# Reschedule of the first projection pairs of the deferred-norm stages: second pair in its own PSUM banks, the rstd broadcast moved inside a unit, and the Vector, Scalar and Pool orders changed to match

A Trainium2 kernel in raw Bass, reviewed for correctness before it was run.

## The reference

~~~python
import jax
import jax.numpy as jnp
from jax import lax
import numpy as np
D_MODEL = 1024
BATCH = 1
SEQ = 512
DEPTH = 2
RET_HEADS = 4
RET_DK = 128
RET_DV = 256
RET_CHUNK = 128
SWA_Q_HEADS = 16
SWA_KV_HEADS = 2
SWA_HEAD_DIM = 64
WINDOW = 128
SWA_BLOCK = 128
D_FF = 2816
ROPE_THETA = 10000.0
NORM_EPS = 1e-6
MAX_POS_OFFSET = 1024
N_MOD = 9
RET_QK_WIDTH = RET_HEADS * RET_DK
RET_V_WIDTH = RET_HEADS * RET_DV
SWA_Q_WIDTH = SWA_Q_HEADS * SWA_HEAD_DIM
SWA_KV_WIDTH = SWA_KV_HEADS * SWA_HEAD_DIM
IN_SPLITS = (RET_QK_WIDTH, RET_QK_WIDTH, RET_V_WIDTH, RET_V_WIDTH, SWA_Q_WIDTH, SWA_KV_WIDTH, SWA_KV_WIDTH, D_MODEL, D_MODEL)
IN_COLS = sum(IN_SPLITS)
kernel_name = 'hybrid_retention_swa_macaron_adaln'
def rmsnorm(x, gain):
    xf = x.astype(jnp.float32)
    y = xf * lax.rsqrt(jnp.mean(xf * xf, axis=-1, keepdims=True) + NORM_EPS)
    return (y * gain.astype(jnp.float32)).astype(x.dtype)
def modulate(h, shift, scale):
    return h * (1 + scale[:, None, :]) + shift[:, None, :]
def swiglu(h, w_up, w_down):
    gate, up = jnp.split(h @ w_up, 2, axis=-1)
    return (jax.nn.silu(gate) * up) @ w_down
def rope_tables(positions, dim):
    inv_freq = 1.0 / (ROPE_THETA ** (jnp.arange(0, dim, 2, dtype=jnp.float32) / dim))
    ang = positions.astype(jnp.float32)[..., None] * inv_freq
    return jnp.cos(ang), jnp.sin(ang)
def apply_rope(x, cos, sin):
    xf = x.astype(jnp.float32)
    x1, x2 = jnp.split(xf, 2, axis=-1)
    c = cos[:, :, None, :]
    s = sin[:, :, None, :]
    return jnp.concatenate([x1 * c - x2 * s, x2 * c + x1 * s], axis=-1).astype(x.dtype)
def head_groupnorm(y):
    mu = jnp.mean(y, axis=-1, keepdims=True)
    var = jnp.mean(jnp.square(y - mu), axis=-1, keepdims=True)
    return (y - mu) * lax.rsqrt(var + NORM_EPS)
def chunkwise_retention(q, k, v):
    B, T, H, dk = q.shape
    dv = v.shape[-1]
    C = RET_CHUNK
    N = T // C
    f32 = jnp.float32
    log_gamma = jnp.log1p(-(2.0 ** (-5.0 - jnp.arange(H, dtype=f32))))
    qc = (q.astype(f32) * (dk ** -0.5)).reshape(B, N, C, H, dk)
    kc = k.astype(f32).reshape(B, N, C, H, dk)
    vc = v.astype(f32).reshape(B, N, C, H, dv)
    idx = jnp.arange(C, dtype=f32)
    rel = idx[:, None] - idx[None, :]
    decay_intra = jnp.where(rel[None] >= 0,
                            jnp.exp(jnp.maximum(rel, 0.0)[None] * log_gamma[:, None, None]),
                            0.0)
    scores = jnp.einsum('bnihd,bnjhd->bnhij', qc, kc) * decay_intra[None, None]
    intra = jnp.einsum('bnhij,bnjhe->bnihe', scores, vc)
    zeta = jnp.exp((C - 1 - idx)[None, :] * log_gamma[:, None])
    xi = jnp.exp((idx + 1)[None, :] * log_gamma[:, None])
    chunk_kv = jnp.einsum('bnjhd,hj,bnjhe->nbhde', kc, zeta, vc)
    gamma_chunk = jnp.exp(C * log_gamma)[None, :, None, None]
    def step(state, kv_n):
        return state * gamma_chunk + kv_n, state
    _, prev_states = lax.scan(step, jnp.zeros((B, H, dk, dv), f32), chunk_kv)
    cross = jnp.einsum('bnihd,nbhde,hi->bnihe', qc, prev_states, xi)
    return (intra + cross).reshape(B, T, H, dv)
def sliding_window_gqa_sinks(q, k, v, sinks):
    B, T, Hq, d = q.shape
    Hkv = k.shape[2]
    G = Hq // Hkv
    C = SWA_BLOCK
    N = T // C
    qb = q.reshape(B, N, C, Hkv, G, d)
    kb = k.reshape(B, N, C, Hkv, d)
    vb = v.reshape(B, N, C, Hkv, d)
    pad = jnp.zeros_like(kb[:, :1])
    k2 = jnp.concatenate([jnp.concatenate([pad, kb[:, :-1]], axis=1), kb], axis=2)
    v2 = jnp.concatenate([jnp.concatenate([pad, vb[:, :-1]], axis=1), vb], axis=2)
    scores = jnp.einsum('bnikgd,bnjkd->bkgnij', qb, k2).astype(jnp.float32) * (d ** -0.5)
    qi = jnp.arange(C)[:, None] + C
    kj = jnp.arange(2 * C)[None, :]
    rel = qi - kj
    band = (rel >= 0) & (rel < WINDOW)
    blk_valid = (jnp.arange(N)[:, None, None] > 0) | (kj >= C)[None]
    mask = band[None] & blk_valid
    scores = jnp.where(mask, scores, -jnp.inf)
    sink = jnp.broadcast_to(sinks.astype(jnp.float32).reshape(Hkv, G)[None, :, :, None, None, None],
                            scores.shape[:-1] + (1,))
    logits = jnp.concatenate([scores, sink], axis=-1)
    m = jnp.max(logits, axis=-1, keepdims=True)
    p = jnp.exp(logits - m)
    probs = p[..., :-1] / jnp.sum(p, axis=-1, keepdims=True)
    out = jnp.einsum('bkgnij,bnjkd->bnikgd', probs.astype(v.dtype), v2)
    return out.reshape(B, T, Hq * d)
def hybrid_mixer(h, cos_r, sin_r, cos_s, sin_s, w_in, sinks, w_branch_ret, w_branch_swa, w_out):
    B, T, _ = h.shape
    offsets = np.cumsum(IN_SPLITS)[:-1]
    rq, rk, rv, rg, sq, sk, sv, gate_r, gate_s = jnp.split(h @ w_in, offsets, axis=-1)
    rq = apply_rope(rq.reshape(B, T, RET_HEADS, RET_DK), cos_r, sin_r)
    rk = apply_rope(rk.reshape(B, T, RET_HEADS, RET_DK), cos_r, sin_r)
    ret = chunkwise_retention(rq, rk, rv.reshape(B, T, RET_HEADS, RET_DV))
    ret = head_groupnorm(ret).reshape(B, T, RET_V_WIDTH).astype(h.dtype)
    ret = jax.nn.silu(rg) * ret
    branch_ret = ret @ w_branch_ret
    sq = apply_rope(sq.reshape(B, T, SWA_Q_HEADS, SWA_HEAD_DIM), cos_s, sin_s)
    sk = apply_rope(sk.reshape(B, T, SWA_KV_HEADS, SWA_HEAD_DIM), cos_s, sin_s)
    sv = sv.reshape(B, T, SWA_KV_HEADS, SWA_HEAD_DIM)
    branch_swa = sliding_window_gqa_sinks(sq, sk, sv, sinks) @ w_branch_swa
    merged = jax.nn.sigmoid(gate_r) * branch_ret + jax.nn.sigmoid(gate_s) * branch_swa
    return merged @ w_out
def setup_inputs(seed: int = 0) -> dict:
    key = jax.random.key(seed)
    ks = jax.random.split(key, 20)
    f32 = jnp.float32
    def dense(k, shape, fan_in, mult=1.0):
        return jax.random.normal(k, shape, f32) * (mult * fan_in ** -0.5)
    def gains(k, shape):
        return 1.0 + 0.05 * jax.random.normal(k, shape, f32)
    x = jax.random.normal(ks[0], (BATCH, SEQ, D_MODEL), f32)
    c = jax.random.normal(ks[1], (BATCH, D_MODEL), f32)
    offset = jax.random.randint(ks[2], (BATCH, 1), 0, MAX_POS_OFFSET, dtype=jnp.int32)
    positions = (offset + jnp.arange(SEQ, dtype=jnp.int32)[None, :]).astype(jnp.int32)
    return {
        'x': x,
        'c': c,
        'positions': positions,
        'norm_ffn1': gains(ks[3], (DEPTH, D_MODEL)),
        'norm_mix': gains(ks[4], (DEPTH, D_MODEL)),
        'norm_ffn2': gains(ks[5], (DEPTH, D_MODEL)),
        'final_norm': gains(ks[6], (D_MODEL,)),
        'w_ada': dense(ks[7], (DEPTH, D_MODEL, N_MOD * D_MODEL), D_MODEL, 0.5),
        'b_ada': 0.02 * jax.random.normal(ks[8], (DEPTH, N_MOD * D_MODEL), f32),
        'ffn1_w_up': dense(ks[9], (DEPTH, D_MODEL, 2 * D_FF), D_MODEL),
        'ffn1_w_down': dense(ks[10], (DEPTH, D_FF, D_MODEL), D_FF),
        'ffn2_w_up': dense(ks[11], (DEPTH, D_MODEL, 2 * D_FF), D_MODEL),
        'ffn2_w_down': dense(ks[12], (DEPTH, D_FF, D_MODEL), D_FF),
        'w_in': dense(ks[13], (DEPTH, D_MODEL, IN_COLS), D_MODEL),
        'sinks': jax.random.normal(ks[14], (DEPTH, SWA_Q_HEADS), f32),
        'w_branch_ret': dense(ks[15], (DEPTH, RET_V_WIDTH, D_MODEL), RET_V_WIDTH),
        'w_branch_swa': dense(ks[16], (DEPTH, SWA_Q_WIDTH, D_MODEL), SWA_Q_WIDTH),
        'w_out': dense(ks[17], (DEPTH, D_MODEL, D_MODEL), D_MODEL),
    }
def reference(x, c, positions, norm_ffn1, norm_mix, norm_ffn2, final_norm, w_ada, b_ada,
              ffn1_w_up, ffn1_w_down, ffn2_w_up, ffn2_w_down, w_in, sinks,
              w_branch_ret, w_branch_swa, w_out):
    cos_r, sin_r = rope_tables(positions, RET_DK)
    cos_s, sin_s = rope_tables(positions, SWA_HEAD_DIM)
    c_act = jax.nn.silu(c)
    for l in range(DEPTH):
        mod = c_act @ w_ada[l] + b_ada[l]
        sh1, sc1, g1, sh2, sc2, g2, sh3, sc3, g3 = jnp.split(mod, N_MOD, axis=-1)
        h = modulate(rmsnorm(x, norm_ffn1[l]), sh1, sc1)
        x = x + 0.5 * g1[:, None, :] * swiglu(h, ffn1_w_up[l], ffn1_w_down[l])
        h = modulate(rmsnorm(x, norm_mix[l]), sh2, sc2)
        x = x + g2[:, None, :] * hybrid_mixer(h, cos_r, sin_r, cos_s, sin_s, w_in[l], sinks[l],
                                              w_branch_ret[l], w_branch_swa[l], w_out[l])
        h = modulate(rmsnorm(x, norm_ffn2[l]), sh3, sc3)
        x = x + 0.5 * g3[:, None, :] * swiglu(h, ffn2_w_up[l], ffn2_w_down[l])
    return rmsnorm(x, final_norm)
_drawn_inputs = setup_inputs
def setup_inputs(seed=0):
    import zlib
    import numpy as np
    out = dict(_drawn_inputs(seed))
    spreads = {}
    factors = {'norm_ffn1': 5.276, 'norm_mix': 3.673, 'norm_ffn2': 5.129, 'sinks': 38.052}
    for name, (base, spread) in spreads.items():
        noise = np.random.default_rng([zlib.crc32(name.encode()), seed]).standard_normal(out[name].shape)
        drawn = base * np.exp(spread * noise) if base else spread * noise
        out[name] = jnp.asarray(drawn.astype(out[name].dtype))
    for name, factor in factors.items():
        out[name] = (out[name] * factor).astype(out[name].dtype)
    return out
~~~

## The kernel before

This version passed the check below.

Parts that the change does not touch are left out, as marked.

~~~python
import numpy as np
import concourse.bass as bass
from concourse import mybir
from contextlib import ExitStack, contextmanager
D, T, DEPTH, P = 1024, 512, 2, 128
FF = 2816
KT = D // P
TT = T // P
FT = FF // P
HALF = FT // 2
RH, DV = 4, 256
QH, HD = 16, 64
EPS = 1e-6
MOD_TILES = 9 * KT
RQ, RK, RG, SQ, SK, SV, GR, GS = 0, 4, 16, 24, 32, 33, 34, 42
RV_COL = 1024
UP_UNIT, DOWN_UNIT = KT * P, HALF * P
HALF_PAIRS = HALF + KT // 2
FFN_PAIRS = 2 * HALF_PAIRS
V_PAIRS = 4
KV_PAIR = FFN_PAIRS
V0 = KV_PAIR + 1
# ... lines 23 to 27 left out
LAYER_PAIRS = FFN2 + FFN_PAIRS
UNGATED = V_PAIRS
LAYER_GATED = LAYER_PAIRS - UNGATED
JOBS, FIRST_JOBS = 36, 8
SCALE_PE, SHIFT_PE, FIRST_BUFS = 6, 4, 9
ACT_COPIES, FIRST_AHEAD = (5, 6, 7), 3
HALF_JOBS = (JOBS - FIRST_JOBS) // 2
GATE_JOBS, MIX_JOBS = HALF - 2, HALF + 4
FOLDS = 4
LAYER_SPLITS = 4 * KT
LAYER_ROPES = 1 + 4 * RH
LAYER_SIDES = 1 + 6 * RH
ADDED = KT - 2
H_IN_A = 2 * KT - HALF
LAYER_SHIFTS = 10
LAYER_USED = 2 + (KT - 1) + 2
LAG = 3
LAYER_STEPS, FIRST_PAIR_STEPS = 142, 13
TWO_PI = 6.283185307179586
RET_BLOCKS = ((0,), (1, 3), (2,))
RET_PARTS = len(RET_BLOCKS)
RET_AT = {0: (0, 0), 1: (1, 0), 3: (1, T - P), 2: (0, 0)}
C1 = 6.28125
C2 = float(np.float32(TWO_PI - C1).view(np.uint32) & 0xFFFFF000)
C2 = float(np.array(int(C2), np.uint32).view(np.float32))
C3 = float(np.float32(TWO_PI - C1 - C2))
ROUND = 12582912.0
MASKED = -1e30
K_ID, K_COL = 0, P
K_FOLD = K_COL + 8
K_DECAY = K_FOLD + P
K_MASK = K_DECAY + RH * T
K_ALL = K_MASK + 2 * T
# ... lines 61 to 83 left out
def decoder(nc, x, c, positions, norm_ffn1, norm_mix, norm_ffn2, final_norm, w_ada, b_ada,
# ... lines 85 to 87 left out
    ACT, ALU, AX = mybir.ActivationFunctionType, mybir.AluOpType, mybir.AxisListType
    ctx = ExitStack()
    with ctx:
        def sb(name, shape, dtype):
            return ctx.enter_context(nc.sbuf_tensor("sb_" + name, shape, dtype))
        def sem(name):
            return ctx.enter_context(nc.semaphore(name))
        XV = sb("x_or_values", [P, KT, T], F)
# ... lines 96 to 100 left out
        K = sb("consts", [P, K_ALL], F)
# ... lines 102 to 145 left out
        V = XV[:, :, :].rearrange("p (h e) t -> p h (e t)", h=RH).rearrange("p h (t e) -> p h t e", e=DV)
# ... lines 147 to 149 left out
        rs_t, rs_v = sm[:, 16:32], sm[:, 32:48]
        smax, neg_m, sink_d, row_sum, exp_sink, rden = (
            [sm[:, 48 + 8 * n + 4 * s:52 + 8 * n + 4 * s] for s in range(2)] for n in range(6))
        neg_mean = sm[:, 96:112]
        ssq = sm[:, 116:116 + TT]
        shift_col = sm[:, 112:116]
        pA = [ctx.enter_context(nc.psum_tensor(f"ps_proj{s}", [P, T], F)) for s in range(2)]
        pM = ctx.enter_context(nc.psum_tensor("ps_mid", [P, 4, T], F))
        pO = ctx.enter_context(nc.psum_tensor("ps_o", [P, T], F))
        pS = ctx.enter_context(nc.psum_tensor("ps_small", [P, T], F))
        last_banks = [pA[0], pA[1], pO, pS]
        pC, pU = pM[:, 3, :], pM[:, 2, 0:4]
        x_spill = nc.dram_tensor("x_spill", [P, KT * T], F, kind="Internal").ap()
        const_in, vec_in, x_in, tables_in = sem("const_in"), sem("vec_in"), sem("x_in"), sem("tables_in")
        landed = [sem("landed0"), sem("landed1")]
        hi_ready, lo_ready = sem("hi_ready"), sem("lo_ready")
        unit_done = sem("unit_done")
        bank_free = [sem("bank_free0"), sem("bank_free1")]
        first_in = [sem(f"first_in{n}") for n in range(2 * KT)]
        first_used, first_step, scale_sum, shift_sum_done, scale_col, scale_mod, first_col, first_mod = (
            sem(n) for n in ("first_used", "first_step", "scale_sum", "shift_sum_done", "scale_col", "scale_mod", "first_col", "first_mod"))
        c_ps, ssq_done, xt_act, xn_done = sem("c_ps"), sem("ssq_done"), sem("xt_act"), sem("xn_done")
        ada_in, ada_used, ada_step = [sem("ada_in0"), sem("ada_in1")], sem("ada_used"), sem("ada_step")
        ada_turn, ada_part_done = sem("ada_turn"), sem("ada_part_done")
        ada_fold, mod_done = sem("ada_fold"), sem("mod_done")
# ... lines 175 to 203 left out
        class Steps:
            def __init__(self, eng, own):
                self.eng, self.sem, self.base, self.n, self.made = eng, own, 0, 0, 0
            def mark(self, ins):
                ins.then_inc(self.sem, 1)
                self.n += 1
# ... lines 210 to 229 left out
        GATE_FOLD, MIX_FOLD, REST_FOLD, NEXT_FOLD = 0, 1, 2, 3
        NORM_SPLIT = {"ffn1": 0, "mix": KT, "ret": 2 * KT, "ffn2": 3 * KT}
        NORM_NO = {"ffn1": 0, "mix": 1, "ret": 2, "ffn2": 3}
        MOD_COL = {"ffn1": 0, "mix": 3 * KT, "ffn2": 6 * KT}
        GAIN_COL = {"ffn1": 8, "mix": 24, "ffn2": 40, "final": 56}
        FFN = (("ffn1", 0), ("ffn2", FFN2))
        STAGE = {"ffn1": 0, "mix": 1, "ffn2": 2}
        SHIFT_NO = {"ffn1": 0, "mix": 4, "ffn2": 6}
        USED_NO = {"ffn1": 0, "mix": 2, "ffn2": KT + 1}
        SHIFT_FOLD = {"mix": MIX_FOLD, "ffn2": MIX_FOLD}
        def stage_no(l, name):
            return 3 * l + STAGE[name]
        def shift_no(l, name):
            return LAYER_SHIFTS * l + SHIFT_NO[name]
        def normalised(name, k):
            if name != "mix" and k < H_IN_A:
                return Ahi[:, HALF + k, :], Alo[:, HALF + k, :]
            return Hhi[:, k, :], Hlo[:, k, :]
        def in_next_layer(eng, l, f, work):
            if f == 0:
                work()
            else:
                with eng.If(l < DEPTH - 1):
                    work()
        def in_last_layer(eng, l, work):
            with eng.If(l > DEPTH - 2):
                work()
# ... lines 257 to 272 left out
        def _(sp):
# ... lines 274 to 310 left out
            with sp.Fori(0, DEPTH) as l:
# ... lines 312 to 335 left out
                for first, end in ((0, 4), (4, KT)):
# ... lines 337 to 339 left out
                    if first == 0:
                        sp.wait_ge(split_lo, LAYER_SPLITS * l + NORM_SPLIT["ffn2"])
                        sp.wait_ge(x_out, 16 * (l + 1))
                        sp.dma_start(XV[:, :, :].rearrange("p k t -> p (k t)"), x_spill).then_inc(x_back, 16)
# ... lines 344 to 354 left out
        def _(pool):
# ... lines 356 to 362 left out
            angles(pool, st, 0, cos_r[:, :], sin_r[:, :], angle_tmp).then_inc(ang_done_r, 1)
            pool.wait_ge(ang_done_r, 1)
            angles(pool, st, 2, cos_s[:, :], sin_s[:, :], angle_tmp).then_inc(ang_done_s, 1)
            def add_squares(no, k):
                pool.wait_ge(sq_ready, KT * no + k + 1)
                if k > 1:
                    pool.wait_ge(sq_used, ADDED * no + k - 1)
                pool.sem_inc(carrier["pool"], 1)
                pool.tensor_tensor(square_sum, square_sum, squares[:, k % 2, :], ALU.add).then_inc(sq_used, 1)
            def shift_products(l, name, b, p, ready, value, between=lambda: None):
                pool.wait_ge(ready, value)
                pool.sem_inc(carrier["pool"], 1)
                for s in range(2):
                    if s:
                        between()
                    no, acc = shift_no(l, name) + 2 * p + s, shift_acc[2 * p + s]
                    if not isinstance(no, int) or no > 0:
                        pool.wait_ge(shift_made, no)
                    pool.wait_ge(landed[s], 16 * (b + p + 1))
                    pool.sem_inc(carrier["pool"], 1)
                    shift = mod[:, MOD_COL[name]:MOD_COL[name] + KT].unsqueeze(2).broadcast_to([P, KT, P])
                    pool.tensor_tensor(shift_tmp.rearrange("p (k c) -> p k c", c=P), raw[s][:, 0:UP_UNIT].rearrange("p (k c) -> p k c", c=P),
                                       shift, ALU.mult).then_inc(shift_read, 1)
                    pool.wait_ge(shift_read, no + 1)
                    pool.sem_inc(carrier["pool"], 1)
# ... lines 388 to 434 left out
        def _(act):
# ... lines 436 to 442 left out
            act.wait_ge(c_ps, 1)
            act.activation(c_act[:, :], pO[:, 0:KT], ACT.Silu).then_inc(c_done, 1)
            def split_weights(b, s, n):
                act.wait_ge(landed[s], 16 * (b + 1))
# ... lines 447 to 462 left out
            def copy_x(k):
                act.wait_ge(xt_ps, k + 1)
                act.activation(XV[:, k, :], pA[k % 2][:, :], ACT.Copy).then_inc(xt_act, 1)
            def load_job(l, q):
                for s in range(2):
# ... lines 468 to 480 left out
            def norm_hi(l, name, k, b):
                act.wait_ge(t_ready, LAYER_SPLITS * l + NORM_SPLIT[name] + k + 1)
                first = 0 if name == "mix" else H_IN_A
                if k == KT - 1:
# ... lines 485 to 489 left out
            def copy_row(l, name):
                act.wait_ge(rb_ready, 4 * l + NORM_NO[name] + 1)
                act.wait_ge(t_ready, LAYER_SPLITS * l + NORM_SPLIT[name] + 2)
                act.activation(rstd_row, pO[:, :], ACT.Copy).then_inc(row_ready, 1)
            def first_pairs(l, f, load):
                name, first = FFN[f]
                b0, g0, a0 = pair_no(l, first), gated_no(l, first), FT * (2 * l + f)
                def gate(p):
                    act.wait_ge(scaled, 4 * l + 2 * f + p + 1)
                    act.wait_ge(bank_free[1], g0 + p + 1)
                    act.activation(side, work, ACT.Silu, bias=shift_col[:, 2 * p:2 * p + 1]).then_inc(bank_free[0], 1)
                def rest(p):
                    act.wait_ge(bank_free[1], g0 + p + 2)
                    act.activation(Ahi[:, p, :], work, ACT.Copy).then_inc(act_hi, 1)
                def hi(*ks):
                    for k in ks:
                        norm_hi(l, name, k, b0 + 1)
                split_weights(b0 + 1, 0, UP_UNIT)
                hi(0)
                copy_row(l, name)
                hi(1)
                gate(0)
                hi(2)
                split_weights(b0 + 1, 1, UP_UNIT)
                hi(3)
                rest(0)
                hi(4)
                split_weights(b0 + 2, 0, UP_UNIT)
                load()
                gate(1)
                hi(5, 6, 7)
                split_weights(b0 + 2, 1, UP_UNIT)
                rest(1)
            def ffn(l, f):
                name, first = FFN[f]
                for half in range(2):
                    b0, g0 = pair_no(l, first + half * HALF_PAIRS), gated_no(l, first + half * HALF_PAIRS)
                    a0 = FT * (2 * l + f) + HALF * half
                    q0 = FIRST_JOBS + HALF_JOBS * half
                    def up(i, n_next, load=None):
                        b, g = b0 + i, g0 + i
                        act.wait_ge(unit_done, 2 * b + 3)
                        act.wait_ge(bank_free[1], g + 1)
                        act.activation(side, pA[0][:, :], ACT.Silu).then_inc(bank_free[0], 1)
                        split_weights(b + 1, 0, n_next)
                        if load:
                            load(l, i)
                        split_weights(b + 1, 1, n_next)
                        act.wait_ge(bank_free[1], g + 2)
                        act.activation(Ahi[:, i, :], work, ACT.Copy).then_inc(act_hi, 1)
                    if half == 0:
                        if f:
# ... lines 542 to 595 left out
            def probs_out(no):
                act.wait_ge(pt_ps, 2 * no + 1)
                act.activation(probs_t[:, 0:T], pM[:, 2, :], ACT.Copy).then_inc(pt_act, 1)
            def swa_out(no, tile):
                act.wait_ge(o_ps, no + 1)
                act.activation(Ahi[:, KT + tile, :], pO[:, :], ACT.Copy).then_inc(o_hi, 1)
            def ret_hi(l, k):
                act.wait_ge(t_ready, LAYER_SPLITS * l + NORM_SPLIT["ret"] + k + 1)
                act.activation(Ahi[:, k, :], tbuf[0], ACT.Copy).then_inc(split_hi, 1)
            act.wait_ge(x_in, 16)
# ... lines 606 to 620 left out
            with act.Fori(0, DEPTH) as l:
                ffn(l, 0)
                b = pair_no(l, KV_PAIR)
                def hi(*ks):
                    for k in ks:
                        norm_hi(l, "mix", k, b)
# ... lines 627 to 740 left out
                ffn(l, 1)
            act.wait_ge(rstd_ready, 4 * DEPTH + 1)
            for n in range(TT):
                act.wait_ge(y_last, n + 1)
                act.activation(out_tok[:, n, T:2 * T], last_banks[n][:, :], ACT.Copy, scale=rstd[:, n:n + 1]).then_inc(o_last, 1)
        @block.vector
        def _(dve):
# ... lines 748 to 791 left out
            def rstd_of(n, scale, ready, value, last_scale=None, sums=None):
# ... lines 793 to 807 left out
                for op in chain[:-1]:
                    st.mark(op())
                    st.wait()
                chain[-1]().then_inc(rstd_ready, 1)
            def gain_of(l, name, no):
                at = MOD_COL[name]
# ... lines 814 to 819 left out
            def norm_tile(l, name, k):
                if k >= 3:
                    dve.wait_ge(split_lo, LAYER_SPLITS * l + NORM_SPLIT[name] + k - 2)
                dve.scalar_tensor_tensor(tbuf[k % 3], pO[:, :] if k < 2 else rstd_row, gain[:, k:k + 1], XV[:, k, :],
                                         ALU.mult, ALU.mult).then_inc(t_ready, 1)
            def norm_lo(l, name, k):
                hi, lo = normalised(name, k)
                at = MOD_COL[name]
                dve.wait_ge(split_hi, LAYER_SPLITS * l + NORM_SPLIT[name] + k + 1)
                dve.scalar_tensor_tensor(lo, tbuf[k % 3], mod[:, at + k:at + k + 1], hi.bitcast(F),
                                         ALU.add, ALU.subtract).then_inc(split_lo, 1)
            def copy_shifts(l, name, p):
                dve.wait_ge(shift_ps, shift_no(l, name) // 2 + p + 1)
                dve.tensor_copy(shift_col[:, 2 * p:2 * p + 2], pU[:, 2 * p:2 * p + 2]).then_inc(shift_cols, 1)
            def first_pairs(l, f):
                name, first = FFN[f]
                b0, g0, a0 = pair_no(l, first), gated_no(l, first), FT * (2 * l + f)
                def gate(p):
                    dve.wait_ge(unit_done, 2 * (b0 + p) + 3)
                    dve.wait_ge(row_ready, stage_no(l, name) + 1)
                    dve.wait_ge(act_lo, a0 + p + 1)
                    dve.tensor_tensor(work, pA[0][:, :], rstd_row, ALU.mult).then_inc(scaled, 1)
                def value(p):
                    dve.wait_ge(unit_done, 2 * (b0 + p) + 4)
                    dve.wait_ge(bank_free[0], g0 + p + 2)
                    dve.wait_ge(shift_cols, shift_no(l, name) // 2 + p + 1)
                    st.mark(dve.tensor_tensor(work, pA[1][:, :], rstd_row, ALU.mult))
                    st.wait()
                    dve.scalar_tensor_tensor(work, work, shift_col[:, 2 * p + 1:2 * p + 2], side, ALU.add, ALU.mult).then_inc(bank_free[1], 1)
                def rest(p):
                    dve.wait_ge(act_hi, a0 + p + 1)
                    dve.tensor_tensor(Alo[:, p, :], work, Ahi[:, p, :].bitcast(F), ALU.subtract).then_inc(act_lo, 1)
                def tile(k):
                    norm_tile(l, name, k)
                def lo(k):
                    norm_lo(l, name, k)
                rstd_of(TT, 1.0 / D, ss_ready, stage_no(l, name) + 1)
                dve.wait_ge(rb_ready, 4 * l + NORM_NO[name] + 1)
                tile(0)
                copy_shifts(l, name, 0)
                tile(1)
                lo(0)
                split_weights(b0 + 1, 0, UP_UNIT, shift_no(l, name) + 2)
                gate(0)
                tile(2)
                lo(1)
                value(0)
                split_weights(b0 + 1, 1, UP_UNIT, shift_no(l, name) + 2)
                tile(3)
                rest(0)
                lo(2)
                tile(4)
                lo(3)
                copy_shifts(l, name, 1)
                gate(1)
                lo(4)
                split_weights(b0 + 2, 0, UP_UNIT)
                tile(5)
                tile(6)
                lo(5)
                tile(7)
                lo(6)
                lo(7)
                value(1)
                split_weights(b0 + 2, 1, UP_UNIT)
                rest(1)
            def add_gated(s, g, b, m):
                dve.wait_ge(unit_done, 2 * b + s + 3)
                dve.scalar_tensor_tensor(XV[:, m, :], pA[s][:, :], half_gate[:, bass.ds(m, 1)], XV[:, m, :],
                                         ALU.mult, ALU.add).then_inc(bank_free[s], 1)
            def halve_gate(l, name):
                at = MOD_COL[name] + 2 * KT
                dve.wait_ge(mod_done, fold_no(l, {"ffn1": GATE_FOLD, "mix": MIX_FOLD, "ffn2": REST_FOLD}[name]) + 2)
                st.mark(dve.tensor_scalar(half_gate[:, :], mod[:, at:at + KT], 0.5, None, ALU.mult))
                st.wait()
                dve.sem_inc(carrier["dve"], 1)
            def ffn(l, f):
                name, first = FFN[f]
                for half in range(2):
# ... lines 899 to 901 left out
                    def up(i, n_next, jobs=None):
# ... lines 903 to 906 left out
                        dve.wait_ge(act_lo, a0 + i + 1)
                        dve.tensor_tensor(work, side, pA[1][:, :], ALU.mult).then_inc(bank_free[1], 1)
                        split_weights(b + 1, 1, n_next)
                        dve.wait_ge(act_hi, a0 + i + 1)
                        dve.tensor_tensor(Alo[:, i, :], work, Ahi[:, i, :].bitcast(F), ALU.subtract).then_inc(act_lo, 1)
                        if jobs:
                            jobs(i)
# ... lines 914 to 1016 left out
            def probs_out(no):
                dve.wait_ge(pt_ps, 2 * no + 2)
                dve.tensor_copy(probs_t[:, T:2 * T], pM[:, 3, :]).then_inc(pt_dve, 1)
            def swa_out(no, tile):
                dve.wait_ge(o_hi, no + 1)
                dve.tensor_tensor(Alo[:, KT + tile, :], pO[:, :], Ahi[:, KT + tile, :].bitcast(F), ALU.subtract).then_inc(o_done, 1)
            def first_sum(n, acc, tile, done):
                col = c_act[:, n % KT:n % KT + 1]
# ... lines 1025 to 1036 left out
            def x_normed(k):
                if k in ACT_COPIES:
                    dve.wait_ge(xt_act, ACT_COPIES.index(k) + 1)
                else:
                    dve.wait_ge(xt_done, k + 1)
                dve.wait_ge(rb_ready, 1)
                dve.tensor_tensor(xn[:, k, :], XV[:, k, :], pO[:, :], ALU.mult).then_inc(xn_done, 1)
            def first_columns(rows, n, at, bank, done, col):
                dve.wait_ge(first_used, done)
                diag = first_diag[:, 0:n * P].rearrange("p (m c) -> p m c", c=P)
# ... lines 1047 to 1056 left out
            for k in range(KT - len(ACT_COPIES)):
                dve.wait_ge(xt_ps, k + 1)
                dve.tensor_copy(XV[:, k, :], pA[k % 2][:, :]).then_inc(xt_done, 1)
            rstd_of(TT, 1.0 / D, ssq_done, TT, sums=ssq)
            for k in range(FIRST_AHEAD, KT):
# ... lines 1062 to 1066 left out
            dve.wait_ge(cols_done, 1)
            first_columns(pM[:, 2:4, :].rearrange("p a t -> p (a t)")[:, 0:SCALE_PE * P], SCALE_PE, KT, pA[0], KT, scale_col).then_inc(scale_mod, 1)
            dve.wait_ge(scale_mod, 1)
            gain_of(0, "ffn1", 0)
# ... lines 1071 to 1079 left out
            dve.wait_ge(first_col, 1)
            dve.tensor_tensor(mod[:, 0:KT - SHIFT_PE], pA[1][:, 0:KT - SHIFT_PE], vcols[:, 64:64 + KT - SHIFT_PE], ALU.add).then_inc(first_mod, 1)
            st.wait()
            st.mark(dve.reduce_sum(first_red[:, 0:SHIFT_PE], diag, AX.X))
# ... lines 1084 to 1086 left out
            for k in range(KT):
                hi, lo = normalised("ffn1", k)
                dve.wait_ge(split_hi, k + 1)
                dve.scalar_tensor_tensor(lo, xn[:, k, :], mod[:, k:k + 1], hi.bitcast(F), ALU.add, ALU.subtract).then_inc(split_lo, 1)
            dve.wait_ge(tables_in, 32)
            st.mark(dve.tensor_scalar(sink[:, :], sink[:, :], -1.0, None, ALU.mult))
            st.wait()
            dve.sem_inc(dve_step, FIRST_PAIR_STEPS)
            with st.loop(0, DEPTH, LAYER_STEPS) as l:
                ffn(l, 0)
                b, g = pair_no(l, KV_PAIR), gated_no(l, KV_PAIR)
                def tile(k):
                    norm_tile(l, "mix", k)
                def lo(k):
                    norm_lo(l, "mix", k)
                def scaled_unit(s, to):
                    dve.wait_ge(unit_done, 2 * b + s + 3)
                    dve.tensor_tensor(to, pA[s][:, :], rstd_row, ALU.mult).then_inc(bank_free[s], 1)
                rstd_of(TT, 1.0 / D, ss_ready, stage_no(l, "mix") + 1)
                dve.wait_ge(rb_ready, 4 * l + NORM_NO["mix"] + 1)
                tile(0)
                copy_shifts(l, "mix", 0)
                tile(1)
                lo(0)
                split_weights(b + 1, 0, UP_UNIT)
                dve.wait_ge(row_ready, stage_no(l, "mix") + 1)
                scaled_unit(0, rq)
                rest = FIRST_JOBS + GATE_JOBS + MIX_JOBS
                ada_store(fold_no(l, REST_FOLD), rest, JOBS - rest, MOD_TILES * l + 2 * rest)
                tile(2)
                lo(1)
                scaled_unit(1, rk)
                tile(3)
                lo(2)
                split_weights(b + 1, 1, UP_UNIT)
                tile(4)
                lo(3)
# ... lines 1124 to 1164 left out
                def middle(i):
# ... lines 1166 to 1169 left out
                    def retention_gate(n):
                        dve.wait_ge(swapped, side0 + 4 + n + 1)
                        dve.scalar_tensor_tensor(silu_g[:, n, :], side, 1.0, pA[n][:, :], ALU.add, ALU.mult).then_inc(bank_free[n], 1)
                    normalise(h0, 0)
                    retention_rope(0, rq)
# ... lines 1175 to 1199 left out
                def tail(i, next_head):
# ... lines 1201 to 1212 left out
                    for e in range(2):
                        dve.wait_ge(ysq, 2 * n0 + e + 1)
                        dve.tensor_tensor(XV[:, 2 * i + e, :], pM[:, 2 + e, :], silu_g[:, e, :], ALU.mult).then_inc(y_free, 1)
                def first_maxima(i):
                    maxima(4 * numbers(i)[3], l, i, 0, 0, 0)
# ... lines 1218 to 1228 left out
                def swa_gate(j, s, middle=lambda: None):
# ... lines 1230 to 1234 left out
                    dve.wait_ge(unit_done, 2 * b + 4)
                    dve.scalar_tensor_tensor(merged_ret[:, m, :], side, 1.0, pA[1][:, :], ALU.add, ALU.mult).then_inc(bank_free[1], 1)
                    split_weights(b + 1, 1, UP_UNIT)
                    middle()
                    dve.wait_ge(rb_ready, 4 * l + 3)
                    dve.wait_ge(split_lo, q)
                    dve.tensor_tensor(tbuf[0], XV[:, m, :], pM[:, bass.ds(j, 1), :].rearrange("p a t -> p (a t)"), ALU.mult).then_inc(t_ready, 1)
                    dve.wait_ge(split_hi, q + 1)
                    dve.tensor_tensor(Alo[:, m, :], tbuf[0], Ahi[:, m, :].bitcast(F), ALU.subtract).then_inc(split_lo, 1)
                swa_gate(0, 0, lambda: rstd_of(TT * RH, 1.0 / DV, var_ps, RH * (l + 1), 0.5))
                swa_gate(0, 1)
# ... lines 1246 to 1248 left out
                with st.loop(0, KT, 0) as m:
# ... lines 1250 to 1253 left out
                    dve.wait_ge(mg_lo, KT * l + m + 1)
                    dve.scalar_tensor_tensor(work, side, 1.0, pA[1][:, :], ALU.add, ALU.mult).then_inc(bank_free[1], 1)
                    dve.wait_ge(bank_free[1], g + 2)
                    dve.tensor_tensor(work, work, merged_ret[:, m, :], ALU.add).then_inc(mg_ready, 1)
                    split_weights(b + 1, 1, UP_UNIT)
                    dve.wait_ge(mg_hi, KT * l + m + 1)
                    dve.tensor_tensor(Alo[:, KT + m, :], work, Ahi[:, KT + m, :].bitcast(F), ALU.subtract).then_inc(mg_lo, 1)
                dve.wait_ge(x_back, 16 * (l + 1))
                halve_gate(l, "mix")
# ... lines 1263 to 1273 left out
            rstd_of(TT, 1.0 / D, ss_ready, 3 * DEPTH + 1)
            dve.wait_ge(rstd_ready, 4 * DEPTH + 1)
            for n in range(TT):
                dve.wait_ge(y_first, n + 1)
                dve.tensor_scalar(out_tok[:, n, 0:T], pM[:, n, :], rstd[:, n:n + 1], None, ALU.mult).then_inc(o_first, 1)
        @block.tensor
        def _(pe):
            pe.sem_inc(unit_done, 2)
            pe.sem_inc(y_ps, 1)
            pe.wait_ge(const_in, 16 * 2)
            pe.transpose(pO[:, 0:KT], vec_rows[0:KT, 0, :], ident[0:KT, 0:KT]).then_inc(c_ps, 1)
            pe.wait_ge(c_done, 1)
            def first_rows(n, rows):
# ... lines 1287 to 1310 left out
            def sum_squares(no):
# ... lines 1312 to 1319 left out
                last.then_inc(ss_ready, 1)
            def product(bank, s, k, hi, lo, first, last):
                w = slice(P * k, P * (k + 1))
                pe.matmul(bank, Whi[s][:, w], hi, start=first, stop=False)
                pe.matmul(bank, Whi[s][:, w], lo, start=False, stop=False)
                return pe.matmul(bank, Wlo[s][:, w], hi, start=False, stop=last)
            def h_tile(k):
                return Hhi[:, k, :], Hlo[:, k, :]
            def a_tile(k):
                return Ahi[:, k, :], Alo[:, k, :]
            def start_unit(b, g, s):
                pe.wait_ge(lo_ready, 2 * b + s + 3)
                pe.wait_ge(bank_free[s], g + 1)
            def unit(b, g, s, tiles, at=0, n=KT, waits={}, used=(), after={}):
                start_unit(b, g, s)
                for k in range(n):
                    if k in waits:
                        pe.wait_ge(*waits[k])
                    last = product(pA[s][:, :], s, k, *tiles(at + k), k == 0, k == n - 1)
                    if k in used:
                        last.then_inc(h_used, 1)
                    if k in after:
                        after[k]()
                last.then_inc(unit_done, 1)
            def shift_sums(l, name, p):
                pe.wait_ge(shift_made, shift_no(l, name) + 2 * p + 2)
                for n in (2 * p, 2 * p + 1):
                    last = pe.matmul(pU[:, n:n + 1], shift_acc[n], ones, start=True, stop=True)
                last.then_inc(shift_ps, 1)
            def first_pair(l, name, b, g, used=(), between=lambda: None):
                no = stage_no(l, name)
                unit(b, g, 0, h_tile, waits={k: (gx_lo, KT * no + k + 1) for k in range(KT)}, after={2: lambda: sum_squares(no)})
                shift_sums(l, name, 0)
                spread_rstd(4 * l + NORM_NO[name], pO, 0).then_inc(rb_ready, 1)
                between()
                unit(b, g, 1, h_tile, used=used)
            def fold_jobs(fold, end, slot, n):
                pe.wait_ge(ada_part_done, end)
                pe.matmul(pC[:, 0:8 * n], fold_rows, ada_part[:, 8 * slot:8 * (slot + n)], start=True, stop=True).then_inc(ada_fold, 1)
            def spread_rstd(no, bank, at):
                pe.wait_ge(rstd_ready, no + 1)
                for t in range(TT):
                    last = pe.matmul(bank[:, P * t:P * (t + 1)], rstd[:, at + t:at + t + 1].broadcast_to([P, P]), ident,
                                     start=True, stop=True)
                return last
            def first_columns(bank, n, acc):
                for m in range(n):
                    last = pe.matmul(bank[:, m:m + 1], acc[:, P * m:P * (m + 1)], ones, start=True, stop=True)
# ... lines 1368 to 1371 left out
            for k in range(FIRST_AHEAD, KT):
                first_rows(k, scale_rows)
                if k == FIRST_AHEAD:
                    spread_rstd(0, pO, 0).then_inc(rb_ready, 1)
            pe.wait_ge(scale_sum, 1)
            pe.wait_ge(xt_act, len(ACT_COPIES))
            first_columns(pA[0], KT - SCALE_PE, scale_acc).then_inc(scale_col, 1)
            for k in range(KT):
                first_rows(KT + k, ((pM[:, 1, :], SHIFT_PE * P, (KT - SHIFT_PE) * P),))
            idle(1)
            pe.wait_ge(shift_sum_done, 1)
            first_columns(pA[1], KT - SHIFT_PE, shift_sum).then_inc(first_col, 1)
            idle(2)
            def ffn(l, f):
                name, first = FFN[f]
                for half in range(2):
                    b0, g0 = pair_no(l, first + half * HALF_PAIRS), gated_no(l, first + half * HALF_PAIRS)
                    a0 = FT * (2 * l + f) + HALF * half
                    q0 = FIRST_JOBS + HALF_JOBS * half
                    def tile(k):
                        return normalised(name, k)
                    def deferred_pairs():
                        first_pair(l, name, b0, g0)
                        unit(b0 + 1, g0 + 1, 0, h_tile)
                        shift_sums(l, name, 1)
                        unit(b0 + 1, g0 + 1, 1, h_tile, used=range(H_IN_A, KT - 1))
                    def pair_by_tile():
                        for s in range(2):
                            start_unit(b0, g0, s)
                        for k in range(KT + LAG):
                            if k < KT:
                                pe.wait_ge(split_lo, k + 1)
                                last = product(pA[0][:, :], 0, k, *tile(k), k == 0, k == KT - 1)
                                if k == KT - 1:
                                    last.then_inc(unit_done, 1)
                            if k >= LAG:
                                last = product(pA[1][:, :], 1, k - LAG, *tile(k - LAG), k == LAG, k == KT + LAG - 1)
                        last.then_inc(unit_done, 1)
                    if half == 0:
                        if f:
                            deferred_pairs()
                        else:
                            with pe.If(l > 0):
                                deferred_pairs()
                            with pe.If(l < 1):
                                pair_by_tile()
                                for s in range(2):
                                    unit(b0 + 1, g0 + 1, s, tile)
                        for s in range(2):
                            unit(b0 + 2, g0 + 2, s, tile, waits={k: (split_lo, LAYER_SPLITS * l + NORM_SPLIT[name] + k + 1) for k in range(KT)})
                    with pe.Fori(0 if half else 3, HALF) as i:
                        for s in range(2):
                            unit(b0 + i, g0 + i, s, tile)
                    def down(j, between=lambda: None):
                        for s in range(2):
                            unit(b0 + HALF + j, g0 + HALF + j, s, a_tile, 0, HALF,
                                 {0: (act_lo, a0 + HALF), HALF - 1: (act_lo, a0 + HALF + 1)})
                            if s == 0:
                                between()
                    def fold_next():
                        with pe.If(l < DEPTH - 1):
                            fold_jobs(fold_no(l, NEXT_FOLD), job_no(l, JOBS + FIRST_JOBS), 0, FIRST_JOBS)
# ... lines 1434 to 1470 left out
            with pe.Fori(0, DEPTH) as l:
                ffn(l, 0)
                rest = GATE_JOBS + MIX_JOBS
                first_pair(l, "mix", pair_no(l, KV_PAIR), gated_no(l, KV_PAIR), range(KT - 1),
                           lambda: fold_jobs(fold_no(l, REST_FOLD), job_no(l, JOBS), rest, JOBS - FIRST_JOBS - rest))
                pe.wait_ge(shift_cols, shift_no(l, "mix") // 2 + 1)
                for j in range(2 * V_PAIRS):
                    b, s = pair_no(l, V0 + j // 2), j % 2
# ... lines 1479 to 1484 left out
                    for t in range(TT):
# ... lines 1486 to 1489 left out
                        for kk in range(2):
                            k = 2 * (j % 4) + kk
                            if j < 4 and t == 0:
                                pe.wait_ge(split_lo, LAYER_SPLITS * l + NORM_SPLIT["mix"] + k + 1)
                            w, tok = slice(T * kk, T * (kk + 1)), slice(P * t, P * (t + 1))
                            pe.matmul(pM[:, t, :], Hhi[:, k, tok], Whi[s][:, w], start=(k == 0), stop=False)
# ... lines 1496 to 1619 left out
_INS = ['x', 'c', 'positions', 'norm_ffn1', 'norm_mix', 'norm_ffn2', 'final_norm', 'w_ada', 'b_ada',
        'ffn1_w_up', 'ffn1_w_down', 'ffn2_w_up', 'ffn2_w_down', 'w_in', 'sinks', 'w_branch_ret',
        'w_branch_swa', 'w_out']
def kernel(**inputs):
# ... lines 1624 to 1628 left out
    args = [nc.dram_tensor(n, a.shape, mybir.dt.from_np(a.dtype), kind="ExternalInput").ap() for n, a in arrays.items()]
    args.append(nc.dram_tensor("out_0", (1, T, D), mybir.dt.float32, kind="ExternalOutput").ap())
# ... lines 1631 to 1634 left out
~~~

## The change

The change keeps TensorE busy while the norm of a stage is still being finished. The second deferred pair of each FFN goes to `pM[:, 0, :]` and `pM[:, 1, :]`, so it need not wait until the first pair is evacuated from `pA`, and the third pair reuses `pA` once the first is free. The rstd broadcast is issued inside the second unit, after k = 2. Weight splits come earlier on the vector and scalar engines, and Pool's second shift products wait until rstd is ready.

~~~diff
--- before.py
+++ after.py
@@ -40,9 +40,9 @@
 ADDED = KT - 2
 H_IN_A = 2 * KT - HALF
 LAYER_SHIFTS = 10
 LAYER_USED = 2 + (KT - 1) + 2
-LAG = 3
+LAG, SPREAD_AT = 3, 2
 LAYER_STEPS, FIRST_PAIR_STEPS = 142, 13
 TWO_PI = 6.283185307179586
 RET_BLOCKS = ((0,), (1, 3), (2,))
 RET_PARTS = len(RET_BLOCKS)
@@ -158,8 +158,9 @@
         pO = ctx.enter_context(nc.psum_tensor("ps_o", [P, T], F))
         pS = ctx.enter_context(nc.psum_tensor("ps_small", [P, T], F))
         last_banks = [pA[0], pA[1], pO, pS]
         pC, pU = pM[:, 3, :], pM[:, 2, 0:4]
+        pair_banks = [pA, [pM[:, 0, :], pM[:, 1, :]]]
         x_spill = nc.dram_tensor("x_spill", [P, KT * T], F, kind="Internal").ap()
         const_in, vec_in, x_in, tables_in = sem("const_in"), sem("vec_in"), sem("x_in"), sem("tables_in")
         landed = [sem("landed0"), sem("landed1")]
         hi_ready, lo_ready = sem("hi_ready"), sem("lo_ready")
@@ -371,8 +372,11 @@
                 pool.tensor_tensor(square_sum, square_sum, squares[:, k % 2, :], ALU.add).then_inc(sq_used, 1)
             def shift_products(l, name, b, p, ready, value, between=lambda: None):
                 pool.wait_ge(ready, value)
                 pool.sem_inc(carrier["pool"], 1)
+                if p:
+                    pool.wait_ge(rstd_ready, 4 * l + NORM_NO[name] + 1)
+                    pool.sem_inc(carrier["pool"], 1)
                 for s in range(2):
                     if s:
                         between()
                     no, acc = shift_no(l, name) + 2 * p + s, shift_acc[2 * p + s]
@@ -507,18 +511,18 @@
                 split_weights(b0 + 1, 0, UP_UNIT)
                 hi(0)
                 copy_row(l, name)
                 hi(1)
+                split_weights(b0 + 1, 1, UP_UNIT)
+                hi(2)
                 gate(0)
-                hi(2)
-                split_weights(b0 + 1, 1, UP_UNIT)
                 hi(3)
                 rest(0)
                 hi(4)
                 split_weights(b0 + 2, 0, UP_UNIT)
                 load()
+                hi(5, 6, 7)
                 gate(1)
-                hi(5, 6, 7)
                 split_weights(b0 + 2, 1, UP_UNIT)
                 rest(1)
             def ffn(l, f):
                 name, first = FFN[f]
@@ -835,16 +839,15 @@
                 name, first = FFN[f]
                 b0, g0, a0 = pair_no(l, first), gated_no(l, first), FT * (2 * l + f)
                 def gate(p):
                     dve.wait_ge(unit_done, 2 * (b0 + p) + 3)
-                    dve.wait_ge(row_ready, stage_no(l, name) + 1)
                     dve.wait_ge(act_lo, a0 + p + 1)
-                    dve.tensor_tensor(work, pA[0][:, :], rstd_row, ALU.mult).then_inc(scaled, 1)
+                    dve.tensor_tensor(work, pair_banks[p][0][:, :], rstd_row, ALU.mult).then_inc(scaled, 1)
                 def value(p):
                     dve.wait_ge(unit_done, 2 * (b0 + p) + 4)
                     dve.wait_ge(bank_free[0], g0 + p + 2)
                     dve.wait_ge(shift_cols, shift_no(l, name) // 2 + p + 1)
-                    st.mark(dve.tensor_tensor(work, pA[1][:, :], rstd_row, ALU.mult))
+                    st.mark(dve.tensor_tensor(work, pair_banks[p][1][:, :], rstd_row, ALU.mult))
                     st.wait()
                     dve.scalar_tensor_tensor(work, work, shift_col[:, 2 * p + 1:2 * p + 2], side, ALU.add, ALU.mult).then_inc(bank_free[1], 1)
                 def rest(p):
                     dve.wait_ge(act_hi, a0 + p + 1)
@@ -853,36 +856,37 @@
                     norm_tile(l, name, k)
                 def lo(k):
                     norm_lo(l, name, k)
                 rstd_of(TT, 1.0 / D, ss_ready, stage_no(l, name) + 1)
+                split_weights(b0 + 1, 0, UP_UNIT, shift_no(l, name) + 2)
                 dve.wait_ge(rb_ready, 4 * l + NORM_NO[name] + 1)
                 tile(0)
-                copy_shifts(l, name, 0)
                 tile(1)
                 lo(0)
-                split_weights(b0 + 1, 0, UP_UNIT, shift_no(l, name) + 2)
-                gate(0)
+                dve.wait_ge(row_ready, stage_no(l, name) + 1)
                 tile(2)
                 lo(1)
+                split_weights(b0 + 1, 1, UP_UNIT, shift_no(l, name) + 2)
+                copy_shifts(l, name, 0)
+                gate(0)
+                tile(3)
+                lo(2)
                 value(0)
-                split_weights(b0 + 1, 1, UP_UNIT, shift_no(l, name) + 2)
-                tile(3)
-                rest(0)
-                lo(2)
                 tile(4)
                 lo(3)
-                copy_shifts(l, name, 1)
-                gate(1)
-                lo(4)
+                rest(0)
                 split_weights(b0 + 2, 0, UP_UNIT)
                 tile(5)
+                lo(4)
                 tile(6)
                 lo(5)
                 tile(7)
                 lo(6)
                 lo(7)
+                copy_shifts(l, name, 1)
+                gate(1)
+                split_weights(b0 + 2, 1, UP_UNIT)
                 value(1)
-                split_weights(b0 + 2, 1, UP_UNIT)
                 rest(1)
             def add_gated(s, g, b, m):
                 dve.wait_ge(unit_done, 2 * b + s + 3)
                 dve.scalar_tensor_tensor(XV[:, m, :], pA[s][:, :], half_gate[:, bass.ds(m, 1)], XV[:, m, :],
@@ -1102,14 +1106,14 @@
                 def scaled_unit(s, to):
                     dve.wait_ge(unit_done, 2 * b + s + 3)
                     dve.tensor_tensor(to, pA[s][:, :], rstd_row, ALU.mult).then_inc(bank_free[s], 1)
                 rstd_of(TT, 1.0 / D, ss_ready, stage_no(l, "mix") + 1)
+                split_weights(b + 1, 0, UP_UNIT)
                 dve.wait_ge(rb_ready, 4 * l + NORM_NO["mix"] + 1)
                 tile(0)
                 copy_shifts(l, "mix", 0)
                 tile(1)
                 lo(0)
-                split_weights(b + 1, 0, UP_UNIT)
                 dve.wait_ge(row_ready, stage_no(l, "mix") + 1)
                 scaled_unit(0, rq)
                 rest = FIRST_JOBS + GATE_JOBS + MIX_JOBS
                 ada_store(fold_no(l, REST_FOLD), rest, JOBS - rest, MOD_TILES * l + 2 * rest)
@@ -1329,14 +1333,15 @@
                 return Ahi[:, k, :], Alo[:, k, :]
             def start_unit(b, g, s):
                 pe.wait_ge(lo_ready, 2 * b + s + 3)
                 pe.wait_ge(bank_free[s], g + 1)
-            def unit(b, g, s, tiles, at=0, n=KT, waits={}, used=(), after={}):
-                start_unit(b, g, s)
+            def unit(b, g, s, tiles, at=0, n=KT, waits={}, used=(), after={}, bank=None, freed=None):
+                start_unit(b, g if freed is None else freed, s)
+                bank = pA[s][:, :] if bank is None else bank
                 for k in range(n):
                     if k in waits:
                         pe.wait_ge(*waits[k])
-                    last = product(pA[s][:, :], s, k, *tiles(at + k), k == 0, k == n - 1)
+                    last = product(bank, s, k, *tiles(at + k), k == 0, k == n - 1)
                     if k in used:
                         last.then_inc(h_used, 1)
                     if k in after:
                         after[k]()
@@ -1345,15 +1350,19 @@
                 pe.wait_ge(shift_made, shift_no(l, name) + 2 * p + 2)
                 for n in (2 * p, 2 * p + 1):
                     last = pe.matmul(pU[:, n:n + 1], shift_acc[n], ones, start=True, stop=True)
                 last.then_inc(shift_ps, 1)
-            def first_pair(l, name, b, g, used=(), between=lambda: None):
+            def first_pair(l, name, b, g, used=(), between=None):
                 no = stage_no(l, name)
+                def spread():
+                    spread_rstd(4 * l + NORM_NO[name], pO, 0).then_inc(rb_ready, 1)
                 unit(b, g, 0, h_tile, waits={k: (gx_lo, KT * no + k + 1) for k in range(KT)}, after={2: lambda: sum_squares(no)})
-                shift_sums(l, name, 0)
-                spread_rstd(4 * l + NORM_NO[name], pO, 0).then_inc(rb_ready, 1)
-                between()
-                unit(b, g, 1, h_tile, used=used)
+                if between:
+                    shift_sums(l, name, 0)
+                    between()
+                unit(b, g, 1, h_tile, used=used, after={SPREAD_AT: spread})
+                if not between:
+                    shift_sums(l, name, 0)
             def fold_jobs(fold, end, slot, n):
                 pe.wait_ge(ada_part_done, end)
                 pe.matmul(pC[:, 0:8 * n], fold_rows, ada_part[:, 8 * slot:8 * (slot + n)], start=True, stop=True).then_inc(ada_fold, 1)
             def spread_rstd(no, bank, at):
@@ -1391,11 +1400,13 @@
                     def tile(k):
                         return normalised(name, k)
                     def deferred_pairs():
                         first_pair(l, name, b0, g0)
-                        unit(b0 + 1, g0 + 1, 0, h_tile)
+                        unit(b0 + 1, g0 + 1, 0, h_tile, bank=pair_banks[1][0], freed=g0)
                         shift_sums(l, name, 1)
-                        unit(b0 + 1, g0 + 1, 1, h_tile, used=range(H_IN_A, KT - 1))
+                        unit(b0 + 1, g0 + 1, 1, h_tile, used=range(H_IN_A, KT - 1), bank=pair_banks[1][1], freed=g0)
+                        for s in range(2):
+                            unit(b0 + 2, g0 + 2, s, tile, waits={k: (split_lo, LAYER_SPLITS * l + NORM_SPLIT[name] + k + 1) for k in range(KT)}, freed=g0 + 1)
                     def pair_by_tile():
                         for s in range(2):
                             start_unit(b0, g0, s)
                         for k in range(KT + LAG):
@@ -1414,12 +1425,11 @@
                             with pe.If(l > 0):
                                 deferred_pairs()
                             with pe.If(l < 1):
                                 pair_by_tile()
-                                for s in range(2):
-                                    unit(b0 + 1, g0 + 1, s, tile)
-                        for s in range(2):
-                            unit(b0 + 2, g0 + 2, s, tile, waits={k: (split_lo, LAYER_SPLITS * l + NORM_SPLIT[name] + k + 1) for k in range(KT)})
+                                for p in range(1, 3):
+                                    for s in range(2):
+                                        unit(b0 + p, g0 + p, s, tile)
                     with pe.Fori(0 if half else 3, HALF) as i:
                         for s in range(2):
                             unit(b0 + i, g0 + i, s, tile)
                     def down(j, between=lambda: None):
~~~

## The check

The check is the build for the chip, then a run in the instruction-level simulator with its race detector on. The run must end, and the outputs must be finite and agree with the reference within bounds. The ways it can end:

A. it passes
B. a data race: two accesses to the same memory (SBUF, PSUM or DRAM) that nothing orders, a PSUM bank conflict among them
C. a semaphore race: a wait that different increments can meet, or an increment or clear that is not ordered with a wait and can change what the wait sees
D. deadlock or hang: instructions wait on each other for ever, whether the build finds the cycle, the simulator stops, or the run times out
E. NaN or inf turns up in an output or on the way
F. wrong values: finite, but they differ from the reference by more than the check allows
G. a read of memory that was never written or still holds another tile's data, or an access out of bounds
H. the build refuses the kernel: no space, an operand or instruction that the hardware rules do not allow, or a check of the builder such as low-precision accumulation
I. the chip stops the program with an error

## The review, before the run

Only the deferred path changes in substance (FFN2 of both layers, FFN1 of layer 1). The mixer's first pair shares `first_pair`. Layer 0's FFN1 keeps `pair_by_tile`; the `split_lo` waits dropped for its pair 2 were already met there.

**Banks `pA` and `pM` 0/1.**
- Pair 1 uses `freed=g0`, so it waits only for `bank_free >= g0+1`. That is right, because it does not touch `pA`.
- Pair 2 uses `freed=g0 + 1`, so it waits for g0+2. `gate(0)` supplies that for `pA[0]` and `value(0)` for `pA[1]`, after their reads.
- Pair 3 waits for g0+4, which needs all three pairs released.
- Earlier mixer reads of `pM` 0/1 lie far back behind `lo_ready` and `split_lo` chains.
- Shapes agree: `pair_banks[p][0][:, :]` slices an AP just as `pC[:, 0:8 * n]` already does.

**Bank `pO`.** The spread writes it after `rstd_ready`. Tiles 0 and 1 read it, and `copy_row` waits for `t_ready` +2 before ACT reads. Interleaving with the open group in `pA[1]` is harmless because the bank differs.

**Cycles.**
- ACT runs split(1,0), hi0, row, hi1, split(1,1), hi2, gate0. DVE runs split(1,0), t0, t1, lo0, t2, lo1, split(1,1), copy, gate0. Each wait points backwards.
- `hi(5)` needs `h_used` from unit (b0+1, 1). That unit needs split(1,1) and the shift sums, but not `value(0)`.
- Pool's new `rstd_ready` wait uses the same number as `spread_rstd`. Its increment precedes DVE's split, which depends on Pool.
- The Pool call order and the mixer's ACT order are not shown. A call ahead of the last `add_squares`, or a `hi(0)` ahead of the split, would hang. Both look unlikely.

**Buffers.**
- `tbuf[k % 3]`: t5 needs lo2, t6 needs lo3, t7 needs lo4, and all precede.
- `work` and `side` remain guarded by `act_lo`, `scaled` and `bank_free`.
- `rstd_row` now has its `row_ready` wait before tile 2.
- Counts of `unit_done`, `h_used` and DVE steps are unchanged.

**Bank `pM[:, 2, :]`, which holds `pU`.** This deserves the least trust. PE writes columns 0:2 in `shift_sums(l, name, 0)` and columns 2:4 in `shift_sums(l, name, 1)`. DVE reads 0:2 in `copy_shifts(l, name, 0)`. Both column pairs lie in one 2 KiB bank on all partitions.

Before, DVE ran `copy_shifts(0)` ahead of `split_weights(b0 + 1, 0, ...)`. PE's unit (b0+1, 0) waits for that split's `lo_ready` (2(b0+1)+3) and precedes the second shift sums. The old `bank_free` wait of g0+2 implied the copy as well.

Now both links are gone. The copy comes after split(b0+1, 0) and even after split(b0+1, 1). Unit (b0+1, 0) needs only the first split and `bank_free >= g0+1`.

The second shift sums then wait only for `shift_made >= shift_no+4`, which comes from Pool and shows no dependence on the copy. `shift_cols` is waited on by PE only in the mixer, not here.

So a PE write and a DVE read of one bank are unordered. The times are also close. Pool's last product read gates DVE's split(b0+1, 1), with the copy right behind. A few Pool adds later the same product gates PE's sums.

The bytes are disjoint, so values would survive in a plain memory model. The Trainium skill's PSUM page counts any two engines on one bank and quadrant as a collision, disjoint columns included. The kernel follows that rule elsewhere: `copy_row` waits for tiles 0 and 1 although all three only read `pO`, and `pU` and `pC` have separate banks. It would first show in layer 0's FFN2. A `pe.wait_ge(shift_cols, shift_no(l, name) // 2 + 1)` before the second sums would close it.

**Numerics.** The products and their order within each group are unchanged. No new uninitialised read was found.

Chances: A 0.23, B 0.65, C 0.02, D 0.06, E 0.01, F 0.01, G 0.01, H 0.01, I 0.00.

Forecast: B.

## The result

The version failed with a data race.

~~~text
PsumBankConflict: PSUM bank conflict (core 0): PE WRITE(ps_mid) and the earlier DVE READ(ps_mid) both use PSUM bank 4, partitions 0-31, and nothing orders them: the earlier instruction is DVE instruction #974 and engine PE is only synchronized with DVE instructions through #967. Two engines may not access one 2048-byte PSUM bank within the same 32-partition quadrant at the same time, reads included and whether or not their bytes overlap (here partitions 0-127 on DVE and 0-127 on PE): the bank is one single-ported RAM per partition and the hardware does not arbitrate. On trn2 the NEFF runs to completion and NRT reports TRAINIUM_NC_ERROR_TYPE_PSUM_COLLISION (NRT_EXEC_COMPLETED_WITH_ERR, code 1004), a colliding read can return corrupted data and a colliding Activation or DVE write is mostly dropped; measured for every pairing of a PE write, an Activation read or write and a DVE read or write in one block, clean across quadrants and across banks. Order the two with a semaphore wait, or put them on different banks. (neuron-cc's scheduler fences such pairs, in a pass concourse does not run; Tile serializes the accesses to each PSUM bank.)
Prior Instruction I-6767 : DVE TensorCopy wait:S[shift_ps]>=R[DVE_tmp_6764] out=[dt.float32@sb_small_set+112:[[128, 128], [1, 2]]] in=[dt.float32@ps_mid_set+1024:[[2048, 128], [1, 2]]]  update:S[shift_cols]++1
Current Instruction I-10261 :  PE Matmult wait:S[shift_made]>=R[PE_tmp_10258] out=[dt.float32@ps_mid_set+1026:[[2048, 128], [1, 1]]] in=[dt.float32@sb_consts_set+132:[[3336, 128], [1, 1]], dt.float32@sb_scratch_set+10752:[[12544, 128], [1, 128]]] start_tensor_calc=True stop_tensor_calc=True tile_size=(128, 128) tile_position=(0, 0) 
~~~

## The repair

A later version passed the same check. Against the failing version:

~~~diff
--- before.py
+++ after.py
@@ -1395,21 +1395,22 @@
                 name, first = FFN[f]
                 for half in range(2):
                     b0, g0 = pair_no(l, first + half * HALF_PAIRS), gated_no(l, first + half * HALF_PAIRS)
                     a0 = FT * (2 * l + f) + HALF * half
                     q0 = FIRST_JOBS + HALF_JOBS * half
                     def tile(k):
                         return normalised(name, k)
                     def deferred_pairs():
                         first_pair(l, name, b0, g0)
-                        unit(b0 + 1, g0 + 1, 0, h_tile, bank=pair_banks[1][0], freed=g0)
+                        for s in range(2):
+                            unit(b0 + 1, g0 + 1, s, h_tile, used=range(H_IN_A, KT - 1) if s else (), bank=pair_banks[1][s], freed=g0)
+                        pe.wait_ge(shift_cols, shift_no(l, name) // 2 + 1)
                         shift_sums(l, name, 1)
-                        unit(b0 + 1, g0 + 1, 1, h_tile, used=range(H_IN_A, KT - 1), bank=pair_banks[1][1], freed=g0)
                         for s in range(2):
                             unit(b0 + 2, g0 + 2, s, tile, waits={k: (split_lo, LAYER_SPLITS * l + NORM_SPLIT[name] + k + 1) for k in range(KT)}, freed=g0 + 1)
                     def pair_by_tile():
                         for s in range(2):
                             start_unit(b0, g0, s)
                         for k in range(KT + LAG):
                             if k < KT:
                                 pe.wait_ge(split_lo, k + 1)
                                 last = product(pA[0][:, :], 0, k, *tile(k), k == 0, k == KT - 1)
~~~

## Why

**The two accesses.** The tool's offsets name both lines. A row of `ps_mid` is 2048 elements, four banks of 512, so offset 1024 is column 0 of `pM[:, 2, :]`, which is `pU`.

- The earlier access is a DVE TensorCopy that waits on `shift_ps`, reads two columns from +1024, writes `sb_small_set+112` (`shift_col`) and updates `shift_cols`. That is `copy_shifts(l, name, 0)`.
- The later access is a PE Matmult that waits on `shift_made` and writes one column at +1026. That is `pU[:, 2:3]`, the first matmul of `shift_sums(l, name, 1)`.

The columns are disjoint, but the bank and the partitions are the same.

**Before the change.** DVE ran `copy_shifts(l, name, 0)` ahead of `split_weights(b0 + 1, 0, ...)` and `gate(0)`. PE ran `unit(b0 + 1, g0 + 1, 0, h_tile)` ahead of the second sums. That unit's `start_unit` waited for two things:

- `lo_ready` of that split, which follows the copy on DVE.
- `bank_free[0]` at g0+2, which ACT raises after DVE's `gate(0)`, also behind the copy.

Either wait ordered the copy before PE's write, though neither was put there for `pU`.

**After the change.** DVE's order is split(b0+1, 0), tile 0, tile 1, lo 0, tile 2, lo 1, split(b0+1, 1), copy. `freed=g0` lowers the bank wait to g0+1. PE's last known point on DVE is then the first split. The second sums wait only for `shift_made` at `shift_no + 4`, which Pool raises.

The tool's numbers fit this. If each split is one DVE instruction and the waits are folded into the instructions they guard, the copy at #974 is seven after the first split, which makes that split #967. The body of `split_weights` is left out, so this count is consistent with the message but not proved by it.

**The repair.** The curing line is `pe.wait_ge(shift_cols, shift_no(l, name) // 2 + 1)`. In `copy_shifts` the matching increment comes from the copy itself. With p = 0 its `shift_ps` wait uses the same number, and `value(0)` waits for that same `shift_cols` value. For FFN2 of layer 0 the number is 6 // 2 + 1 = 4. DVE runs its copies in order, so `copy_shifts(l, name, 1)` cannot supply this value first. The wait makes PE's write follow the finished read. It is a real ordering and does not merely silence the check.

Moving `shift_sums(l, name, 1)` behind unit (b0+1, 1) is not a cure by itself. That unit waits for split(b0+1, 1), which still stands just before the copy on DVE, and its bank wait is still g0+1. PE would still trail by one instruction (not run). The move lets PE do unit (b0+1, 1) before it may have to wait for the copy.

No cycle is visible with the wait in the old place either. The copy needs `shift_sums(l, name, 0)` and split(b0+1, 1), and neither depends on the second sums (not run). Folding the two `unit` calls into `for s in range(2)` changes no arguments and has nothing to do with the fault.

**Not settled.** The message does not name the layer or stage. By the printed code FFN2 of layer 0 is the first to run `deferred_pairs`. The wait and the move were only run together.

## On a chip

It can do harm on a chip. The Trainium skill's PSUM page reports that a TensorE write meeting a VectorE read in one bank and 32-partition quadrant, disjoint columns included, ends the run with status 1004 and mostly gives the reader wrong data (less of it for a small footprint), which here would be the shift columns added to the first pair. The accesses must actually overlap in time, and no run shown tells how often this small copy would meet the matmul.

## The review in hindsight

The forecast was right, and the review named the bank, both accesses and the missing order. The deciding step was asking why the old order had been safe. It found two links, `lo_ready` of the first split and the `bank_free` wait at g0+2, and then checked each against the new text: "Now both links are gone." It also did not accept disjoint columns as a defence, and the tool's message makes the same point.

The line it proposed, `pe.wait_ge(shift_cols, shift_no(l, name) // 2 + 1)` before the second sums, is the one the repair adds.

One remark carried less weight than it appears to. The closeness in time ("A few Pool adds later the same product gates PE's sums") leans on bodies that are left out. The verdict did not need it, because the detector objects to missing order and not to nearness.

## What to carry to other kernels

When a reschedule moves an instruction past another engine's wait point, or loosens a bank wait, list everything the old wait ordered by accident, including accesses to buffers it was not written for. For PSUM, do this by bank and 32-partition quadrant, not by column: a read of columns 0:2 and a matmul into column 2 need an order. Attach the wait to the semaphore the reader itself raises, as the repair does with `shift_cols`, so that the order does not hang on where unrelated instructions stand, and check the count again after each reordering.
